# Retuned convolution tap split, reordered layer-norm steps, per-chunk waits before the down projections, and a restructured final norm and store

A Trainium2 kernel in raw Bass, reviewed for correctness before it was run.

## The reference

~~~python
import jax, jax.numpy as jnp
from jax import lax
import numpy as np
D_MODEL = 1024
BATCH = 1
SEQ = 256
DEPTH = 2
DEC_BATCH = 1
DEC_SEQ = 512
PAST_LEN = 128
N_MIXERS = 2
D_FF = 2816
FFN_RESIDUAL_WEIGHT = 0.5
CONV_WIDTH = 31
CONV_HALF = CONV_WIDTH // 2
N_HEADS = 8
QK_NOPE_DIM = 128
QK_ROPE_DIM = 64
V_HEAD_DIM = 128
Q_LORA_RANK = 384
KV_LORA_RANK = 256
ROPE_THETA = 10000.0
Q_BLOCK = 128
NORM_EPS = 1e-6
kernel_name = 'hybrid_conformer_mla_encoder'
def rms_norm(x, g):
    xf = x.astype(jnp.float32)
    y = xf * lax.rsqrt(jnp.mean(xf * xf, axis=-1, keepdims=True) + NORM_EPS)
    return (y * g.astype(jnp.float32)).astype(x.dtype)
def layer_norm(x, g, b):
    xf = x.astype(jnp.float32)
    mu = jnp.mean(xf, axis=-1, keepdims=True)
    var = jnp.mean(jnp.square(xf - mu), axis=-1, keepdims=True)
    y = (xf - mu) * lax.rsqrt(var + NORM_EPS)
    return (y * g.astype(jnp.float32) + b.astype(jnp.float32)).astype(x.dtype)
def swiglu(x, w_gate, w_up, w_down):
    return (jax.nn.silu(x @ w_gate) * (x @ w_up)) @ w_down
def conv_module(x, w_pw1, b_pw1, w_dw, b_dw, ln_g, ln_b, w_pw2, b_pw2):
    h = x @ w_pw1 + b_pw1
    h = h[..., :D_MODEL] * jax.nn.sigmoid(h[..., D_MODEL:])
    h = lax.conv_general_dilated(
        h, w_dw[:, None, :], window_strides=(1,), padding=[(CONV_HALF, CONV_HALF)],
        dimension_numbers=('NWC', 'WIO', 'NWC'), feature_group_count=D_MODEL) + b_dw
    h = jax.nn.silu(layer_norm(h, ln_g, ln_b))
    return h @ w_pw2 + b_pw2
def rope_tables(seq):
    pos = jnp.arange(seq, dtype=jnp.float32)
    inv_freq = ROPE_THETA ** (-jnp.arange(0, QK_ROPE_DIM, 2, dtype=jnp.float32) / QK_ROPE_DIM)
    ang = pos[:, None] * inv_freq[None, :]
    return jnp.cos(ang), jnp.sin(ang)
def apply_rope(x, cos, sin):
    half = QK_ROPE_DIM // 2
    x1, x2 = x[..., :half], x[..., half:]
    out = jnp.concatenate([x1 * cos - x2 * sin, x2 * cos + x1 * sin], axis=-1)
    return out.astype(x.dtype)
def mla(x, w_dq, q_norm_g, w_uq, w_dkv, kv_norm_g, w_uk, w_uv, w_o):
    B, S, _ = x.shape
    cos, sin = rope_tables(S)
    c_q = rms_norm(x @ w_dq, q_norm_g)
    q = (c_q @ w_uq).reshape(B, S, N_HEADS, QK_NOPE_DIM + QK_ROPE_DIM)
    q_nope = q[..., :QK_NOPE_DIM]
    q_rope = apply_rope(q[..., QK_NOPE_DIM:], cos[:, None, :], sin[:, None, :])
    kv_a = x @ w_dkv
    c_kv = rms_norm(kv_a[..., :KV_LORA_RANK], kv_norm_g)
    k_rope = apply_rope(kv_a[..., KV_LORA_RANK:], cos, sin)
    k_nope = (c_kv @ w_uk).reshape(B, S, N_HEADS, QK_NOPE_DIM)
    v = (c_kv @ w_uv).reshape(B, S, N_HEADS, V_HEAD_DIM)
    scale = (QK_NOPE_DIM + QK_ROPE_DIM) ** -0.5
    n_blk = S // Q_BLOCK
    qn_blocks = q_nope.reshape(B, n_blk, Q_BLOCK, N_HEADS, QK_NOPE_DIM).transpose(1, 0, 2, 3, 4)
    qr_blocks = q_rope.reshape(B, n_blk, Q_BLOCK, N_HEADS, QK_ROPE_DIM).transpose(1, 0, 2, 3, 4)
    def attend(blk):
        qn, qr = blk
        s = (jnp.einsum('bqhd,bkhd->bhqk', qn, k_nope, preferred_element_type=jnp.float32)
             + jnp.einsum('bqhr,bkr->bhqk', qr, k_rope, preferred_element_type=jnp.float32))
        p = jax.nn.softmax(s * scale, axis=-1).astype(v.dtype)
        return jnp.einsum('bhqk,bkhd->bqhd', p, v)
    o = lax.map(attend, (qn_blocks, qr_blocks))
    o = o.transpose(1, 0, 2, 3, 4).reshape(B, S, N_HEADS * V_HEAD_DIM)
    return o @ w_o
def encoder_layer(x, ffn1, mix_pre_g, mixer_fn, mixer_params, mix_post_g, ffn2):
    pre1, wg1, wu1, wd1, post1 = ffn1
    x = x + FFN_RESIDUAL_WEIGHT * rms_norm(swiglu(rms_norm(x, pre1), wg1, wu1, wd1), post1)
    x = x + rms_norm(mixer_fn(rms_norm(x, mix_pre_g), *mixer_params), mix_post_g)
    pre2, wg2, wu2, wd2, post2 = ffn2
    x = x + FFN_RESIDUAL_WEIGHT * rms_norm(swiglu(rms_norm(x, pre2), wg2, wu2, wd2), post2)
    return x
def setup_inputs(seed: int = 0) -> dict:
    key = jax.random.key(seed)
    ks = iter(jax.random.split(key, 64))
    def w(shape, fan_in):
        return jax.random.normal(next(ks), shape, jnp.float32) * fan_in ** -0.5
    def g(n):
        return 1.0 + 0.01 * jax.random.normal(next(ks), (n,), jnp.float32)
    def b(n):
        return 0.01 * jax.random.normal(next(ks), (n,), jnp.float32)
    p = {}
    p['x_prompt'] = jax.random.normal(next(ks), (BATCH, SEQ, D_MODEL), jnp.float32)
    p['x_sample'] = jax.random.normal(next(ks), (DEC_BATCH, DEC_SEQ, D_MODEL), jnp.float32)
    def add_ffn(prefix):
        p[prefix + '_pre_g'] = g(D_MODEL)
        p[prefix + '_w_gate'] = w((D_MODEL, D_FF), D_MODEL)
        p[prefix + '_w_up'] = w((D_MODEL, D_FF), D_MODEL)
        p[prefix + '_w_down'] = w((D_FF, D_MODEL), D_FF)
        p[prefix + '_post_g'] = g(D_MODEL)
    add_ffn('l0_ffn1')
    p['l0_mix_pre_g'] = g(D_MODEL)
    p['l0_conv_w_pw1'] = w((D_MODEL, 2 * D_MODEL), D_MODEL)
    p['l0_conv_b_pw1'] = b(2 * D_MODEL)
    p['l0_conv_w_dw'] = w((CONV_WIDTH, D_MODEL), CONV_WIDTH)
    p['l0_conv_b_dw'] = b(D_MODEL)
    p['l0_conv_ln_g'] = g(D_MODEL)
    p['l0_conv_ln_b'] = b(D_MODEL)
    p['l0_conv_w_pw2'] = w((D_MODEL, D_MODEL), D_MODEL)
    p['l0_conv_b_pw2'] = b(D_MODEL)
    p['l0_mix_post_g'] = g(D_MODEL)
    add_ffn('l0_ffn2')
    add_ffn('l1_ffn1')
    p['l1_mix_pre_g'] = g(D_MODEL)
    p['l1_mla_w_dq'] = w((D_MODEL, Q_LORA_RANK), D_MODEL)
    p['l1_mla_q_norm_g'] = g(Q_LORA_RANK)
    p['l1_mla_w_uq'] = w((Q_LORA_RANK, N_HEADS * (QK_NOPE_DIM + QK_ROPE_DIM)), Q_LORA_RANK)
    p['l1_mla_w_dkv'] = w((D_MODEL, KV_LORA_RANK + QK_ROPE_DIM), D_MODEL)
    p['l1_mla_kv_norm_g'] = g(KV_LORA_RANK)
    p['l1_mla_w_uk'] = w((KV_LORA_RANK, N_HEADS * QK_NOPE_DIM), KV_LORA_RANK)
    p['l1_mla_w_uv'] = w((KV_LORA_RANK, N_HEADS * V_HEAD_DIM), KV_LORA_RANK)
    p['l1_mla_w_o'] = w((N_HEADS * V_HEAD_DIM, D_MODEL), N_HEADS * V_HEAD_DIM)
    p['l1_mix_post_g'] = g(D_MODEL)
    add_ffn('l1_ffn2')
    return p
def reference(x_prompt, x_sample,
              l0_ffn1_pre_g, l0_ffn1_w_gate, l0_ffn1_w_up, l0_ffn1_w_down, l0_ffn1_post_g,
              l0_mix_pre_g, l0_conv_w_pw1, l0_conv_b_pw1, l0_conv_w_dw, l0_conv_b_dw,
              l0_conv_ln_g, l0_conv_ln_b, l0_conv_w_pw2, l0_conv_b_pw2, l0_mix_post_g,
              l0_ffn2_pre_g, l0_ffn2_w_gate, l0_ffn2_w_up, l0_ffn2_w_down, l0_ffn2_post_g,
              l1_ffn1_pre_g, l1_ffn1_w_gate, l1_ffn1_w_up, l1_ffn1_w_down, l1_ffn1_post_g,
              l1_mix_pre_g, l1_mla_w_dq, l1_mla_q_norm_g, l1_mla_w_uq, l1_mla_w_dkv,
              l1_mla_kv_norm_g, l1_mla_w_uk, l1_mla_w_uv, l1_mla_w_o, l1_mix_post_g,
              l1_ffn2_pre_g, l1_ffn2_w_gate, l1_ffn2_w_up, l1_ffn2_w_down, l1_ffn2_post_g):
    layers = (
        ((l0_ffn1_pre_g, l0_ffn1_w_gate, l0_ffn1_w_up, l0_ffn1_w_down, l0_ffn1_post_g),
         l0_mix_pre_g,
         (l0_conv_w_pw1, l0_conv_b_pw1, l0_conv_w_dw, l0_conv_b_dw,
          l0_conv_ln_g, l0_conv_ln_b, l0_conv_w_pw2, l0_conv_b_pw2),
         l0_mix_post_g,
         (l0_ffn2_pre_g, l0_ffn2_w_gate, l0_ffn2_w_up, l0_ffn2_w_down, l0_ffn2_post_g)),
        ((l1_ffn1_pre_g, l1_ffn1_w_gate, l1_ffn1_w_up, l1_ffn1_w_down, l1_ffn1_post_g),
         l1_mix_pre_g,
         (l1_mla_w_dq, l1_mla_q_norm_g, l1_mla_w_uq, l1_mla_w_dkv,
          l1_mla_kv_norm_g, l1_mla_w_uk, l1_mla_w_uv, l1_mla_w_o),
         l1_mix_post_g,
         (l1_ffn2_pre_g, l1_ffn2_w_gate, l1_ffn2_w_up, l1_ffn2_w_down, l1_ffn2_post_g)),
    )
    mixers = (conv_module, mla)
    def trunk(x):
        for i in range(DEPTH):
            ffn1, mix_pre_g, mixer_params, mix_post_g, ffn2 = layers[i]
            x = encoder_layer(x, ffn1, mix_pre_g, mixers[i % N_MIXERS], mixer_params, mix_post_g, ffn2)
        return x
    y_prompt = trunk(x_prompt)
    y_sample = trunk(x_sample)
    return (y_prompt, y_sample)
_drawn_inputs = setup_inputs
def setup_inputs(seed=0):
    import zlib
    import numpy as np
    out = dict(_drawn_inputs(seed))
    spreads = {}
    factors = {'l0_ffn1_pre_g': 7.749,
     'l0_ffn1_post_g': 8.0,
     'l0_mix_pre_g': 7.321,
     'l0_conv_b_pw1': 4.33,
     'l0_conv_ln_g': 5.233,
     'l0_conv_ln_b': 4.063,
     'l0_mix_post_g': 7.168,
     'l0_ffn2_pre_g': 8.0,
     'l0_ffn2_post_g': 8.0,
     'l1_ffn1_pre_g': 8.0,
     'l1_ffn1_post_g': 8.0,
     'l1_mix_pre_g': 8.0,
     'l1_mla_q_norm_g': 8.0,
     'l1_mla_kv_norm_g': 8.0,
     'l1_mix_post_g': 64.0,
     'l1_ffn2_pre_g': 64.0,
     'l1_ffn2_post_g': 64.0,
     'l0_conv_b_dw': 4.219,
     'l0_conv_b_pw2': 3.575}
    for name, (base, spread) in spreads.items():
        noise = np.random.default_rng([zlib.crc32(name.encode()), seed]).standard_normal(out[name].shape)
        drawn = base * np.exp(spread * noise) if base else spread * noise
        out[name] = __import__('jax').numpy.asarray(drawn.astype(out[name].dtype))
    for name, factor in factors.items():
        out[name] = (out[name] * factor).astype(out[name].dtype)
    return out
~~~

## The kernel before

This version passed the check below.

Parts that the change does not touch are left out, as marked.

~~~python
from contextlib import ExitStack
import concourse.bass as bass
from concourse import mybir
F32 = mybir.dt.float32
F32R = mybir.dt.float32r
I32 = mybir.dt.int32
ALU = mybir.AluOpType
ACT = mybir.ActivationFunctionType
AX_X = mybir.AxisListType.X
P = 128
D_MODEL = 1024
KT = D_MODEL // P
D_FF = 2816
PROMPT, SAMPLE = 256, 512
TOK = PROMPT + SAMPLE
TILES = TOK // P
HALF = TOK // 2
WIDE = 512
EPS = 1e-6
SUBS = ("ffn", "conv", "ffn", "ffn", "mla", "ffn")
CHUNKS = D_FF // P
FFN_BLOCKS = ((0, 4), (4, 2), (6, 4), (10, 4), (14, 4), (18, 4))
PLAIN = 4
FFNS = [b for b, kind in enumerate(SUBS) if kind == "ffn"]
ROW_BLOCKS = ((0, 4), (4, 4))
TAPS = 31
PE_TAPS = (0, 4, 4, 4, 5, 6, 8, 11)
POOL_TAPS = (9, 9, 9, 9, 8, 8, 8, 7)
DVE_TAPS = [TAPS - p - g for p, g in zip(PE_TAPS, POOL_TAPS)]
CHAINED = [sum(DVE_TAPS[:c]) for c in range(9)]
PRODUCTS = [sum(POOL_TAPS[:c]) for c in range(9)]
POOLED = [sum(g - 1 for g in POOL_TAPS[:c]) for c in range(9)]
PAD = TAPS // 2
SEG = PROMPT + 2 * PAD
PADDED = SEG + SAMPLE + 2 * PAD
CONV_OUT = PADDED - 2 * PAD
PART = CONV_OUT // 2
CIN_SLOTS = 4
HEADS = 8
NOPE, ROPE, VDIM = 128, 64, 128
Q_RANK, KV_RANK = 384, 256
QT, KVT = Q_RANK // P, KV_RANK // P
LAT = QT + KVT + 1
KV_COLS = KV_RANK + ROPE
PAIRS = HEADS // 2
SCALE = float(NOPE + ROPE) ** -0.5
KEYS = SAMPLE // P
QK = 6 * HEADS
SEED = float(0x5F3759DF - (1 << 31))
ROOT_GAIN = 1024.0 / 27.0
# ... lines 51 to 56 left out
RING = 8
MLA_SLOTS = (0, 1, 2, 3, 4, 5, 6, 7, 0, 1, 2, 3, 0, 1, 2, 3, 0, 1, 2, 4, 5, 6, 7)
DQ, LATENT_W = 0, 4
QN_UNIT, KV_UNIT = (3, 9, 11, 13), (8, 10, 12, 14)
# ... lines 61 to 91 left out
UNITS = len(SLOT)
LOADS = [sum(SLOT[i] == SLOT[u] and LOADED[i] for i in range(u + 1)) for u in range(UNITS)]
WHERE = [sum(LOADED[:u]) for u in range(UNITS)]
TASKS = []
# ... lines 96 to 105 left out
VEC = {}
# ... lines 107 to 110 left out
VECS = _col
PRE_ROW, POST_ROW, PW2_ROW, Q_ROW, KV_ROW, ROWS = 0, 6, 12, 13, 14, 15
PRODUCTS7 = (("A11", "B11"), ("S2", "T2"), ("A12", "B21"), ("S3", "T3"), ("S1", "T1"), ("A22", "T4"), ("S4", "B22"))
PAIR_UNIT = {"B11": (0, 0), "B21": (0, 1), "T3": (1, 0), "B22": (1, 1), "T1": (2, 0), "T2": (2, 1), "T4": (3, 0)}
PAIR_BANKS = ((0, 1, 2), (3, 6, 7))
PAIR_OUT = ((2, 2, 0, 1), (4, 5, 1, 0), (5, 6, 0, 0), (6, 7, 1, 1))
SUM_STEPS = [(1, "h"), (1, "l"), (1, "s"), (3, "h"), (3, "l"), (3, "s"), (1, "p"), (2, "h"),
             (2, "l"), (2, "s"), (3, "p"), (2, "p"), (4, "h"), (4, "l"), (4, "s"), (4, "p")]
SUMS_BEHIND = {2: (0,), 3: (1, 2), 4: (3, 4, 5), 5: (6, 7, 8), 6: (9, 10, 11), 9: (12,), 12: (13,), 15: (14,), 18: (15,)}
SUMS_READY = {i: SUM_STEPS.index((i, "p")) + 1 for i in range(1, 5)}
LAST_BANKS = (4, 5, 0, 1, 4, 5, 0, 1, 2, 3, 4, 5)
# ... lines 122 to 125 left out
Q_KEYS = [(0, PROMPT) if t < 2 else (PROMPT, SAMPLE) for t in range(TILES)]
# ... lines 127 to 164 left out
def plan():
# ... lines 166 to 177 left out
    def number_ups(b, order):
        for c, half in order:
            s.q[b, c, half] = len(s.q)
    def down(b, n, t, h, j):
        c0, nc = blocks(b)[n]
        d = len(s.d)
# ... lines 184 to 197 left out
        for i in range(7):
            s.weights(until=u + (0, 2, 2, 2, 2, 3, 3)[i])
            s.add(2.08, "pair", b, c, g, i, m)
            for k, last in ((0, 2), (2, 4), (3, 5), (1, 6)):
                if i == last:
                    s.free(u + k, "pair", 7 * m + i + 1)
            if (c, g, i) == (CHUNKS - 2, 1, 3):
                s.add(0, "reload", b)
            s.weights()
    def last_down(b):
        n = len(blocks(b)) - 1
        more = b + 1 < len(SUBS)
        for t in range(TILES + 1):
            if more and t >= 2:
                s.add(0, "x_square", b + 1, t - 2)
            if t >= 1:
                s.add(0, "gain", b, t - 1)
            for h in range(2):
                if t < TILES:
                    down(b, n, t, h, 2 * t + h)
                if more and t == TILES - 1 and h == 0:
                    turn(b + 1, 2)
            if t < TILES:
                s.add(0, "square", b, t)
            if more and t >= 2:
                s.add(0, "norms", b, t - 1)
            elif t >= 1:
                s.add(0, "post", b, t - 1)
            if more and t in (3, 4):
                turn(b + 1, t - 3)
    def turn(b, t):
        s.add(0.9, "turn", b, t)
        if SUBS[b] == "ffn" and b > 0:
            s.add(0, "spill", b, t)
    def convolution(b):
        dve = pool = s.clock
        at_d, at_p, inputs = [0, 0], [0, 0], [0]
        tapped, added = {0: 0.0, KT - 1: 0.0}, {}
        def splits(**until):
            nonlocal pool
            before_ = s.split
# ... lines 239 to 320 left out
    for b, kind in enumerate(SUBS):
# ... lines 322 to 346 left out
                                s.add(0, "block_sum", b, k)
            last_down(b)
        elif kind == "conv":
            first = [(c, half) for half in range(2) for c in range(2)]
            rest = [(c, half) for c in range(2, KT) for half in range(2)]
            number_ups(b, first + rest)
            opening(b, first[:2])
            convolution(b)
            s.weights(until=row_unit(b, 7))
            for t in range(3):
                s.add(0.9, "stats", t)
            s.add(0.9, "back", 0)
            s.add(0.9, "back", 1)
            s.add(0.9, "stats", 3)
            for t in range(TILES):
                for h in range(2):
                    down(b, 0, t, h, 2 * t + h)
                if t + 2 < TILES:
                    s.add(0.9, "back", t + 2)
                if t + 4 < TILES:
                    s.add(0.9, "stats", t + 4)
            last_down(b)
        else:
            q_parts = iter(range(TILES))
            kv_parts = iter(range(TILES))
            def lat_turn(which, t):
                s.lat_turn[which, t] = len(s.lat_turn)
                s.add(0.35, "lat_turn", which, t)
            def latent(which):
                t = next(q_parts if which == "q" else kv_parts)
# ... lines 377 to 446 left out
def trunk(nc, x_in, weights, vectors, rows, rope_in, ident_in, y_out, x_kept):
    work = plan()
    with ExitStack() as ctx:
        place, spot = [(nc.sbuf_base + 31) // 32 * 32], {}
        def sbuf(name, shape, dt=F32):
# ... lines 452 to 456 left out
            return nc.alloc_sbuf_tensor_at(name, shape, dt, offset=spot[name])
        def over(name, shape, offset, dt=F32):
            return nc.alloc_sbuf_tensor_at(name, shape, dt, offset=offset)
        def sem(name):
            return ctx.enter_context(nc.semaphore(name))
# ... lines 462 to 479 left out
        spare = (place[0] + 31) // 32 * 32
        room = nc.sbuf_usable_end - spare
        block_bytes = 2 * 4 * HALF * 4
        sums = {1: over("sum1", [P, 2, 4, HALF], spare, F32R), 2: over("sum2", [P, 2, 4, HALF], spot["x"], F32R),
                3: over("sum3", [P, 2, 4, HALF], spot["x"] + block_bytes, F32R), 4: xn[:, :, 0:4, 0:HALF]}
        raw_sums = {i: over(f"raw_sum{i}", [P, 2, 4, HALF], at) for i, at in (
            (1, spare), (2, spot["x"]), (3, spot["x"] + block_bytes))}
        raw_sums[4] = over("raw_sum4", [P, 2, KT, TOK], spot["xn"])[:, :, 0:4, 0:HALF]
        first_p, r_sum, u_sum = (over(n, [P, HALF], spare + block_bytes + i * HALF * 4)
                                 for i, n in enumerate(("first_p", "r_sum", "u_sum")))
        gates = [act_out[:, 0, 0:HALF], act_out[:, 1, 0:HALF], junk[:, 0:HALF], junk[:, WIDE:WIDE + HALF]]
        assert room >= block_bytes + 3 * HALF * 4, room
        cin = over("cin", [P, CIN_SLOTS, D_MODEL], spot["y"])
        co = over("co", [P, KT, TOK], spot["hid"])
        pacc = over("pacc", [P, 2, CONV_OUT], spare)
        tap_w = over("tap_w", [P, 2, max(PE_TAPS), P], spare + (2 * CONV_OUT * 4 + 31) // 32 * 32)
        tap_out = [t[:, 0:CONV_OUT] for t in (y[:, 4, :], y[:, 5, :], junk)]
        xh = over("xh", [P, 2, D_MODEL], spare)
        zs = over("zs", [P, 2, KT, P], spare + 2 * D_MODEL * 4)
        lat_tok = over("lat_tok", [P, TILES, Q_RANK + KV_RANK], spare)
        lat = over("lat", [P, 2, LAT, TOK], spot["y"], F32R)
        lat_g = over("lat_g", [P, Q_RANK + KV_RANK], spot["hid"] + 4 * TOK * 4)
        qn = over("qn", [P, 2, 2, TOK], spot["hid"] + 4 * TOK * 4, F32R)
        kn = over("kn", [P, 2, 2, TOK], spot["w_hi"] + 4 * D_MODEL * 4, F32R)
        val = over("val", [P, 2, 2, TILES, VDIM], spot["w_stage"] + 4 * D_MODEL * 4, F32R)
        qr7 = [over("qr7_hi", [P, TOK], spot["g_pre"], F32R), over("qr7_lo", [P, TOK], spot["junk"], F32R)]
        probs = over("probs", [P, 3, SAMPLE], spare)
# ... lines 507 to 512 left out
        ps = ctx.enter_context(nc.psum_tensor("ps", [P, 8, WIDE], F32))
# ... lines 514 to 544 left out
        def cols(half):
            return slice(half * HALF, (half + 1) * HALF)
        def toks(t):
            return slice(t * P, (t + 1) * P)
        def half_row(h):
            return slice(h * WIDE, (h + 1) * WIDE)
        def v(name, k):
            return vec[:, VEC[name] + k:VEC[name] + k + 1]
        def norm_no(b, t):
            return b * TILES + t
        key_tok = [act_out.rearrange("p a n -> p (a n)")[:, t * P:(t + 1) * P] for t in range(TILES)]
# ... lines 556 to 582 left out
        def wait_free(engine, u):
# ... lines 584 to 588 left out
            elif what == "out":
                engine.wait_ge(out_full, n)
            elif what == "pair":
                engine.wait_ge(pair_full, n)
# ... lines 593 to 618 left out
        LN_BANKS = (0, 2, 6)
        block = ctx.enter_context(nc.Block())
        @block.sync
        def _(sp):
            def row(to, n, loaded):
                sp.dma_start(to, rows[n:n + 1, :].broadcast_to([P, D_MODEL])).then_inc(loaded, 16)
            def load(u):
                sp.dma_start(w_stage[:, SLOT[u], :], weights[WHERE[u]]).then_inc(w_loaded[SLOT[u]], 16)
            def load_x(t):
                sp.dma_start(x[:, t, :], x_in[toks(t), :]).then_inc(x_loaded[t], 16)
            load_x(0)
            row(g_pre[:, :], PRE_ROW, pre_loaded)
            sp.dma_start(ident[:, :], ident_in).then_inc(ident_loaded, 16)
            load_x(1)
            load_x(2)
# ... lines 634 to 642 left out
            row(g_post[:, :], POST_ROW, post_loaded)
            sp.dma_start(vec[:, :], vectors).then_inc(vec_loaded, 16)
            sp.dma_start(rope[:, :, :, :], rope_in).then_inc(rope_loaded, 16)
            load(6)
            load(7)
            for u in [i for i in range(RING, UNITS) if LOADED[i]]:
                for b, kind in enumerate(SUBS):
                    middle = UNIT0[b] + (KV_UNIT[1] if kind == "mla" else 9)
                    if u == middle and b > 0:
                        sp.wait_ge(y_gain, TILES * b)
                        row(g_post[:, :], POST_ROW + b, post_loaded)
                    if u == middle and kind != "mla" and b + 1 < len(SUBS):
                        sp.wait_ge(xn_ready, TILES * (b + 1))
                        row(g_pre[:, :], PW2_ROW if kind == "conv" else PRE_ROW + b + 1, pre_loaded)
                if u == UNIT0[2]:
                    sp.wait_ge(y_done, work.out_start[1] + 2 * TILES)
                    row(g_pre[:, :], PRE_ROW + 2, pre_loaded)
                if u == UNIT0[4] + LATENT_W:
                    sp.wait_ge(out_full, work.out_end[3])
                    sp.dma_start(lat_g[:, 0:Q_RANK], rows[Q_ROW:Q_ROW + 1, 0:Q_RANK].broadcast_to([P, Q_RANK])
                                 ).then_inc(lat_g_loaded, 16)
                    sp.dma_start(lat_g[:, Q_RANK:], rows[KV_ROW:KV_ROW + 1, 0:KV_RANK].broadcast_to([P, KV_RANK])
                                 ).then_inc(lat_g_loaded, 16)
                wait_free(sp, u)
                if u == row_unit(4, 4):
                    row(g_pre[:, :], PRE_ROW + 5, pre_loaded)
                load(u)
            for t in range(TILES):
                sp.wait_ge(x_done, norm_no(5, t) + 1)
                sp.dma_start(y_out[toks(t), :], x[:, t, :]).then_inc(stored, 16)
            sp.wait_ge(stored, 16 * TILES)
        @block.gpsimd
        def _(pool):
            done = [0, 0]
            for kind, *at in work.steps:
                if kind == "split":
                    done[0] += 1
                elif kind == "rope_q" and at[0] < 4:
                    done[1] += 4
                if kind == "rope_q" and at[0] < 4:
                    pool.wait_ge(lat_full, 2 * TILES)
                    if at[0] == 3:
                        pool.wait_ge(lat_done, 2 * TILES)
# ... lines 686 to 705 left out
                    n, (b1, b2, t12, t4) = 4 * SUM_NO[u], [w_stage[:, SLOT[u + i], :] for i in range(4)]
                    for i in range(2):
                        pool.wait_ge(w_loaded[SLOT[u + i]], 16 * LOADS[u + i])
                        wait_free(pool, u + 2 + i)
                    pool.tensor_tensor(t12[:, 0:WIDE], b2[:, 0:WIDE], b1[:, 0:WIDE], ALU.subtract).then_inc(w_sum, 1)
                    pool.wait_ge(w_sum, n + 1)
                    pool.tensor_tensor(t12[:, WIDE:], b2[:, WIDE:], t12[:, 0:WIDE], ALU.subtract).then_inc(w_sum, 1)
                    pool.tensor_tensor(b2[:, 0:WIDE], b2[:, WIDE:], b2[:, 0:WIDE], ALU.subtract).then_inc(w_sum, 1)
                    pool.wait_ge(w_sum, n + 2)
                    pool.tensor_tensor(t4[:, 0:WIDE], b1[:, WIDE:], t12[:, WIDE:], ALU.subtract).then_inc(w_sum, 1)
                elif kind == "gain":
                    b, t = at
                    if t > 0:
                        pool.wait_ge(x_done, norm_no(b, t))
                    pool.wait_ge(y_sq, 2 * norm_no(b, t) + 2)
                    if t == 0:
                        pool.wait_ge(post_loaded, 16 * (b + 1))
                    pool.tensor_tensor(y[:, t, :], y[:, t, :], g_post[:, :], ALU.mult).then_inc(y_gain, 1)
                elif kind == "product":
                    c, k = at
                    if k > 0:
                        n = PRODUCTS[c] + k
                        pool.wait_ge(product_done, n + 1)
                        if k == 1 and c >= 2:
                            pool.wait_ge(conv_done, c - 1)
                        if k > 1:
                            pool.wait_ge(pool_added, POOLED[c] + k - 1)
                        so_far = tap_out[(n - 1) % 3] if k == 1 else pacc[:, c % 2, :]
                        pool.tensor_tensor(pacc[:, c % 2, :], so_far, tap_out[n % 3], ALU.add).then_inc(pool_added, 1)
                elif kind == "back":
                    t, = at
                    for i in range(2):
# ... lines 738 to 742 left out
        def _(pe):
# ... lines 744 to 753 left out
            def up(b, c, half, part, q):
                bank, u, r = 2 * (q % 2), column_unit(b, c), q - work.up_start[b]
                if part == 0:
                    pe.wait_ge(w_split, u + 2)
                    pe.wait_ge(turn_done, 2 * norm_no(b, 3 * half + 3))
                    if r < 2:
                        if b > 0:
                            pe.wait_ge(y_done, work.out_end[b - 1] - 4 + 2 * r)
                    else:
                        pe.wait_ge(up_done, q - 1)
                for k in range(4 * part, 4 * part + 4):
                    for g in range(2):
# ... lines 766 to 769 left out
            def winograd(b, c, g, i, m):
                u, (a, w) = UNIT["pair", b, c, g, 0], PRODUCTS7[i]
                unit_, column = PAIR_UNIT[w]
                if i == 0:
                    pe.wait_ge(pair_done if g else gate_done, 4 * (m // 2))
                pe.wait_ge(w_split, u + (1, 3, 3, 3, 3, 4, 4)[i])
                if a[0] == "S":
# ... lines 777 to 779 left out
                elif i == 5 and g:
                    pe.wait_ge(pair_done, 4 * (m // 2) + 1)
                elif i >= 4:
                    pe.wait_ge(pair_sum, 7 * m + i - 3)
                for k in range(4):
                    mm = mm3(ps[:, PAIR_BANKS[g][i % 3], 0:HALF], unit(u + unit_, column * WIDE + k * P, P),
                             [input_block(a, j, k) for j in range(2)], k == 0, k == 3)
                mm.then_inc(pair_full, 1)
            def down(b, n, t, h, j, d):
                c0, nc_ = blocks(b)[n]
                last = n == len(blocks(b)) - 1
                if SUBS[b] == "ffn":
                    if t == 0 and (h == 0 or not last):
                        pe.wait_ge(w_split, row_unit(b, c0 + nc_ - 1, 1 if last else h) + 1)
                    if t in (0, 3) and h == 0:
                        if n == 0:
                            pe.wait_ge(up_done, work.q[b, PLAIN - 1, t // 3] + 1)
                        else:
                            pe.wait_ge(pair_done, 4 * (work.pairs[b, c0 + nc_ - 2, 1] // 2) + (3 if t == 0 else 4))
                elif j == 0:
                    pe.wait_ge(w_split, row_unit(b, c0 + nc_ - 1) + 1)
                if SUBS[b] == "ffn":
                    pass
                elif SUBS[b] == "conv":
                    pe.wait_ge(ln_done, 2 * t + n + 1)
                else:
                    pe.wait_ge(o_done, 3 * (c0 + nc_ - 1) + t // 2 + 1)
                if not last:
                    if d >= 2:
                        pe.wait_ge(y_done, d - 1)
                elif j < 2:
                    pe.wait_ge(y_done, d - 1)
                elif 4 <= j < 8:
                    pe.wait_ge(y_done, d - 3)
                elif j >= 10:
                    pe.wait_ge(y_done, d - 5)
                for k in range(nc_):
                    if SUBS[b] == "ffn":
                        src, w = both(hid, k, toks(t)), unit(row_unit(b, c0 + k, h), k % 2 * WIDE, WIDE)
                    else:
                        src, w = both(xn, c0 + k, toks(t)), unit(row_unit(b, c0 + k), h * WIDE, WIDE)
                    mm = mm3(ps[:, out_bank(last, j), :], src, w, k == 0, k == nc_ - 1)
                mm.then_inc(out_full, 1)
            def turn(b, t):
                no = norm_no(b, t)
                pe.wait_ge(xn_ready, no + 1)
                for i in range(2):
                    if t in (2, 4) and b > 0:
                        pe.wait_ge(y_done, work.out_end[b - 1] - (2 if t == 2 else 0))
                    elif t in (0, 1) and no > 0:
                        pe.wait_ge(turn_done, 2 * (no - 1) + i + 1)
# ... lines 831 to 836 left out
            def taps(c):
                pe.wait_ge(pads, 3 * min(c + 1, CIN_SLOTS))
                pe.wait_ge(up_done, work.q[1, c, 1] + 1)
                pe.wait_ge(tap_w_ready, c)
                if c >= 2:
                    pe.wait_ge(conv_done, c - 1)
                else:
                    pe.wait_ge(turn_done, 2 * norm_no(2, 0))
                for i in range(PE_TAPS[c]):
                    at = tap_in(c, TAPS - PE_TAPS[c] + i)
# ... lines 847 to 849 left out
                mm.then_inc(taps_full, 1)
            def stats(t):
                base = LN_BANKS[t % 3]
                pe.wait_ge(conv_done, KT)
# ... lines 854 to 857 left out
                mm.then_inc(ln_full, 1)
            def back(t):
                base = LN_BANKS[t % 3]
                for i in range(2):
# ... lines 862 to 866 left out
            def latent(which, t, i):
                pe.wait_ge(turn_done, 2 * norm_no(4, t + 1))
                pe.wait_ge(w_split, UNIT0[4] + (3 if which == "q" else 7))
                if i < 4:
                    pe.wait_ge(y_done, work.out_end[3] - 5 + i)
                else:
                    pe.wait_ge(lat_done, i - 3)
# ... lines 874 to 878 left out
            def lat_turn(which, t):
                pe.wait_ge(lat_done, work.lat[which, t] + 1)
                if t == 0:
                    pe.wait_ge(turn_done, 2 * norm_no(4, 5))
                else:
                    pe.wait_ge(lat_turned, work.lat_turn[which, t - 1] + 1)
                bank, c0 = (4, 0) if which == "q" else (5, Q_RANK)
                for k in range(3):
# ... lines 887 to 889 left out
            def rope_q(t):
                pe.wait_ge(lat_turned, work.lat_turn["q", t] + 1)
                pe.wait_ge(w_split, UNIT0[4] + 8)
                if t < 2:
# ... lines 894 to 908 left out
            def proj(h, i):
                no, bank, p, e = 6 * h + i, i % 2, h // 2, h % 2 * P
                if no < 2:
                    pe.wait_ge(lat_done, 9 + no)
                    pe.wait_ge(lat_turned, work.lat_turn["q", 3 * no + 2] + 1)
                else:
                    pe.wait_ge(proj_done, no - 1)
# ... lines 916 to 1005 left out
        def _(act):
# ... lines 1007 to 1013 left out
            def up(b, c, half, part, q):
# ... lines 1015 to 1018 left out
                if SUBS[b] == "conv":
                    if q - work.up_start[b] >= 2:
                        act.wait_ge(up_done, q - 1)
                    act.activation(act_out[:, q % 2, 0:HALF], ps[:, bank + 1, 0:HALF], ACT.Sigmoid,
                                   bias=v("b_pw1", KT + c)).then_inc(act_done, 1)
# ... lines 1024 to 1052 left out
            def spill(b, t):
                act.wait_ge(xn_ready, norm_no(b, t) + 1)
                act.dma_start(x_kept[toks(t), :], x[:, t, :]).then_inc(spilled, 16)
            def reload(b):
                act.wait_ge(pair_full, 7 * work.pairs[b, CHUNKS - 2, 1] + 4)
                for t in range(TILES):
                    act.dma_start(x[:, t, :], (x_kept if b > 0 else x_in)[toks(t), :]).then_inc(x_loaded[t], 16)
            squares = [(x_loaded[0], 0)]
            def squared(ins, done, n):
                ins.then_inc(done, 1)
                squares[0] = (done, n)
            def square(b, t):
                for h in range(2):
                    act.wait_ge(y_done, work.out_end[b] - 2 * (TILES - t) + h + 1)
                    act.wait_ge(*squares[0])
                    squared(act.activation(junk[:, half_row(h)], y[:, t, half_row(h)], ACT.Square,
# ... lines 1069 to 1081 left out
            def x_square(b, t):
                act.wait_ge(x_done, norm_no(b - 1, t) + 1)
                square_x(b, t)
            def turn(b, t):
                for i in range(2):
                    act.wait_ge(turn_full, 2 * norm_no(b, t) + i + 1)
                    act.activation(xn[:, 0, 4 * i:4 * i + 4, toks(t)], ps[:, turn_bank(t) + i, :].rearrange(
                        "p (a n) -> p a n", a=4), ACT.Copy).then_inc(turn_hi, 1)
# ... lines 1090 to 1096 left out
            def product(c, k):
                n = PRODUCTS[c] + k
                act.wait_ge(up_done, work.q[1, c, 1] + 1)
                act.wait_ge(*squares[0])
                if n >= 3:
                    c_ = max(i for i in range(KT) if PRODUCTS[i] <= n - 3)
                    act.wait_ge(pool_added, POOLED[c_] + max(n - 3 - PRODUCTS[c_], 1))
                act.activation(tap_out[n % 3], tap_in(c, DVE_TAPS[c] + k), ACT.Copy,
                               scale=v("w_dw", c * TAPS + DVE_TAPS[c] + k)).then_inc(product_done, 1)
            def back(t):
                base = LN_BANKS[t % 3]
                for i in range(2):
# ... lines 1109 to 1124 left out
            def lat_turn(which, t):
                k0, bank = (0, 4) if which == "q" else (QT, 5)
                act.wait_ge(lat_turn_full, work.lat_turn[which, t] + 1)
                act.activation(lat[:, 0, k0:k0 + 3, toks(t)], ps[:, bank, 0:3 * P].rearrange(
                    "p (a n) -> p a n", a=3), ACT.Copy).then_inc(lat_hi, 1)
# ... lines 1130 to 1147 left out
            def score(n):
# ... lines 1149 to 1152 left out
                act.activation(probs[:, n % 3, 0:nk], ps[:, 2 + n % 2, 0:nk], ACT.Exp, bias=soft[:, 1, n % 3:n % 3 + 1],
                               scale=SCALE, accum_out=soft[:, 2, n % 3:n % 3 + 1]).then_inc(s_exp, 1)
            def probs_turn(n):
                nt, j = Q_KEYS[n % 6][1] // P, n // 2
# ... lines 1157 to 1161 left out
            def value(j):
                act.wait_ge(pv_full, j + 1)
                q0 = j % 3 * 2 * P
                act.activation(xn[:, 0, j // 3, q0:q0 + 2 * P], ps[:, 6 + j % 2, 0:2 * P], ACT.Copy).then_inc(o_hi, 1)
            vec_waited = False
            for kind, *at in work.steps:
                if kind == "up" and SUBS[at[0]] == "conv" and not vec_waited:
                    act.wait_ge(vec_loaded, 16)
                    vec_waited = True
# ... lines 1171 to 1215 left out
        def _(dve):
# ... lines 1217 to 1220 left out
            def inverse_root(c):
# ... lines 1222 to 1233 left out
                dve.wait_ge(newton, steps[0])
            def columns(which, t):
                return [stat[:, which, t, i:i + 1] for i in range(8)]
            def take(b, c, half, q):
# ... lines 1238 to 1242 left out
                dve.tensor_tensor(hid[:, 1, c - c0, cols(half)], up_ps, hid[:, 0, c - c0, cols(half)].bitcast(F32),
                                  ALU.subtract).then_inc(up_done, 1)
            def winograd(b, c, g, i, m):
                no = m // 2
# ... lines 1247 to 1257 left out
                def low(o):
                    if g:
# ... lines 1260 to 1262 left out
                        dve.tensor_tensor(hid[:, 1, at_, cols(half)], out_of(o), hid[:, 0, at_, cols(half)].bitcast(F32),
                                          ALU.subtract).then_inc(pair_done, 1)
                if i == 6:
                    low(2)
# ... lines 1267 to 1294 left out
            def block_sum(b, n):
                i, part = SUM_STEPS[n]
                f = FFNS.index(b)
                if (i, part) == (4, "h"):
                    dve.wait_ge(up_full, work.q[b, PLAIN - 1, 0] + 1)
                if (i, part) == (3, "h") and f > 0:
                    dve.wait_ge(spilled, 16 * TILES * f)
# ... lines 1302 to 1306 left out
                dve.tensor_tensor(out, one, two, op).then_inc(sum_step, 1)
            def down(b, n, t, h, j, d):
                last = n == len(blocks(b)) - 1
                src, dst = ps[:, out_bank(last, j), :], y[:, t, half_row(h)]
                dve.wait_ge(out_full, d + 1)
                if n > 0:
                    dve.tensor_tensor(dst, dst, src, ALU.add).then_inc(y_done, 1)
                elif SUBS[b] == "conv":
                    dve.wait_ge(pre_loaded, 48)
                    dve.tensor_tensor(dst, src, g_pre[:, half_row(h)], ALU.add).then_inc(y_done, 1)
                else:
                    dve.tensor_copy(dst, src).then_inc(y_done, 1)
            def add_scaled(b, t, r):
                dve.wait_ge(y_gain, norm_no(b, t) + 1)
                if SUBS[b] == "ffn":
                    dve.wait_ge(x_loaded[t], 16 * (FFNS.index(b) + 2))
                dve.scalar_tensor_tensor(x[:, t, :], y[:, t, :], r, x[:, t, :], ALU.mult, ALU.add
                                         ).then_inc(x_done, 1)
            def scale_next(b, t, r):
                if t == 0:
                    dve.wait_ge(pre_loaded, 16 * (b + 1 + (b > 1)))
                dve.scalar_tensor_tensor(y[:, t, :], x[:, t, :], r, g_pre[:, :], ALU.mult, ALU.mult
                                         ).then_inc(xn_ready, 1)
            def post(b, t):
                c = columns(0, t)
                dve.wait_ge(y_sq, 2 * norm_no(b, t) + 2)
                stepped(dve.tensor_scalar(c[2], c[0], c[1], root_eps(factor(b)), ALU.add, ALU.add))
                inverse_root(c)
                add_scaled(b, t, c[7])
            def pre(b, t):
                c = columns(1, t)
                dve.wait_ge(x_sq, norm_no(b, t) + 1)
                stepped(dve.tensor_scalar(c[2], c[0], root_eps(), None, ALU.add))
                inverse_root(c)
                scale_next(b, t, c[7])
            def norms(b, t):
                post_c, pre_c = columns(0, t), columns(1, t - 1)
                v_, y0, h_, p_, y1, r_ = (pair[:, t % 2, i, :] for i in range(6))
                dve.wait_ge(y_sq, 2 * norm_no(b, t) + 2)
                stepped(dve.tensor_scalar(v_[:, 0:1], post_c[0], post_c[1], root_eps(factor(b)), ALU.add, ALU.add))
                dve.wait_ge(x_sq, norm_no(b + 1, t - 1) + 1)
                stepped(dve.tensor_scalar(v_[:, 1:2], pre_c[0], root_eps(), None, ALU.add))
                dve.wait_ge(newton, steps[0])
# ... lines 1350 to 1367 left out
            def turn(b, t):
                for i in range(2):
                    dve.wait_ge(turn_hi, 2 * norm_no(b, t) + i + 1)
                    dst = [xn[:, j, 4 * i:4 * i + 4, toks(t)] for j in range(2)]
                    dve.tensor_tensor(dst[1], ps[:, turn_bank(t) + i, :].rearrange("p (a n) -> p a n", a=4),
                                      dst[0].bitcast(F32), ALU.subtract).then_inc(turn_done, 1)
            def glu(b, c, half, q):
# ... lines 1375 to 1381 left out
                for f, t, to in spans:
                    ins = dve.scalar_tensor_tensor(cin[:, slot, to:to + t - f], ps[:, 2 * (q % 2), f:t], v("b_pw1", c),
                                                   act_out[:, q % 2, f:t], ALU.add, ALU.mult)
                ins.then_inc(up_done, 1)
            def chain(c, j):
                w = v("w_dw", c * TAPS + j)
                if j == 0:
                    dve.wait_ge(pads, 3 * min(c + 1, CIN_SLOTS))
                    dve.wait_ge(up_done, work.q[1, c, 1] + 1)
                    if c == 0:
                        dve.wait_ge(y_done, work.out_end[0])
                    elif c < KT - 1:
                        dve.wait_ge(taps_full, c)
# ... lines 1395 to 1402 left out
            def convolved(c):
# ... lines 1404 to 1417 left out
                ins.then_inc(conv_done, 1)
            def stats(t):
                base, c = LN_BANKS[t % 3], columns(0, t)
                dve.wait_ge(ln_full, t + 1)
# ... lines 1422 to 1461 left out
            def lat_turn(which, t):
                k0, bank = (0, 4) if which == "q" else (QT, 5)
                dve.wait_ge(lat_hi, work.lat_turn[which, t] + 1)
                dve.tensor_tensor(lat[:, 1, k0:k0 + 3, toks(t)], ps[:, bank, 0:3 * P].rearrange("p (a n) -> p a n", a=3),
                                  lat[:, 0, k0:k0 + 3, toks(t)].bitcast(F32), ALU.subtract).then_inc(lat_turned, 1)
            def rope_q(t):
                at = ROPE // 2
# ... lines 1469 to 1518 left out
            def value(j):
                q0 = j % 3 * 2 * P
                dve.wait_ge(o_hi, j + 1)
                dve.tensor_tensor(xn[:, 1, j // 3, q0:q0 + 2 * P], ps[:, 6 + j % 2, 0:2 * P],
                                  xn[:, 0, j // 3, q0:q0 + 2 * P].bitcast(F32), ALU.subtract).then_inc(o_done, 1)
            waited = [False, False]
            for kind, *at in work.steps:
                if kind == "glu" and not waited[0]:
                    dve.wait_ge(vec_loaded, 16)
                    waited[0] = True
                if kind == "latent" and not waited[1]:
                    dve.wait_ge(rope_loaded, 16)
                    waited[1] = True
                if kind == "take":
                    take(*at)
                elif kind == "pair":
                    winograd(*at)
                elif kind == "block_sum":
                    block_sum(*at)
                elif kind == "down":
                    down(*at)
                elif kind == "post":
                    post(*at)
                elif kind == "pre":
                    pre(*at)
                elif kind == "norms":
                    norms(*at)
                elif kind == "turn":
                    turn(*at)
                elif kind == "glu":
                    glu(*at)
                elif kind == "chain":
                    chain(*at)
                elif kind == "convolved":
                    convolved(*at)
                elif kind == "stats":
                    stats(*at)
                elif kind == "latent":
# ... lines 1557 to 1573 left out
WEIGHT_SETS = (("ffn", "l0_ffn1_"), ("conv", "l0_conv_"), ("ffn", "l0_ffn2_"),
               ("ffn", "l1_ffn1_"), ("mla", "l1_mla_"), ("ffn", "l1_ffn2_"))
PRE = ("l0_ffn1_pre_g", "l0_mix_pre_g", "l0_ffn2_pre_g", "l1_ffn1_pre_g", "l1_mix_pre_g", "l1_ffn2_pre_g")
POST = tuple(n.replace("_pre_", "_post_") for n in PRE)
def kernel(**inputs):
# ... lines 1579 to 1589 left out
    def tiles(w):
        return w.reshape(-1, P, w.shape[1]).transpose(1, 0, 2)
    def columns(w, c):
        put(tiles(w[:, c * P:(c + 1) * P]))
    for kind, pre in WEIGHT_SETS:
# ... lines 1595 to 1655 left out
    args = [nc.dram_tensor(n, t.shape, F32, kind="ExternalInput").ap() for n, t in arrays.items()]
    out = nc.dram_tensor("y_out", (TOK, D_MODEL), F32, kind="ExternalOutput").ap()
    kept = nc.dram_tensor("x_kept", (TOK, D_MODEL), F32, kind="Internal").ap()
# ... lines 1659 to 1662 left out
~~~

## The change

The change shortens idle stretches. It moves three taps of the last channel tile from the vector engine to the GpSimd path, and it starts the first convolution down projection before the second layer-norm turn-back. The FFN down projections now wait chunk by chunk for their hidden operand instead of for the whole block. In the last sub-layer the inverse root is split from the scaling, and the last tile's gain is computed into a spare buffer while its squares are still being summed. That last tile is then scaled and stored in two halves, so the tail of the kernel overlaps better.

~~~diff
--- before.py
+++ after.py
@@ -24,9 +24,9 @@
 FFNS = [b for b, kind in enumerate(SUBS) if kind == "ffn"]
 ROW_BLOCKS = ((0, 4), (4, 4))
 TAPS = 31
 PE_TAPS = (0, 4, 4, 4, 5, 6, 8, 11)
-POOL_TAPS = (9, 9, 9, 9, 8, 8, 8, 7)
+POOL_TAPS = (9, 9, 9, 9, 8, 8, 8, 10)
 DVE_TAPS = [TAPS - p - g for p, g in zip(PE_TAPS, POOL_TAPS)]
 CHAINED = [sum(DVE_TAPS[:c]) for c in range(9)]
 PRODUCTS = [sum(POOL_TAPS[:c]) for c in range(9)]
 POOLED = [sum(g - 1 for g in POOL_TAPS[:c]) for c in range(9)]
@@ -206,25 +206,42 @@
             s.weights()
     def last_down(b):
         n = len(blocks(b)) - 1
         more = b + 1 < len(SUBS)
+        if not more:
+            for t in range(TILES + 1):
+                if t >= 1:
+                    if t < TILES:
+                        s.add(0, "gain", b, t - 1)
+                    s.add(0, "root", b, t - 1)
+                if t < TILES:
+                    down(b, n, t, 0, 2 * t)
+                if t == TILES - 1:
+                    s.add(0, "last_gain", b, 0)
+                    s.add(0, "last_gain", b, 1)
+                if t >= 1:
+                    s.add(0, "scale", b, t - 1)
+                if t < TILES:
+                    down(b, n, t, 1, 2 * t + 1)
+                    s.add(0, "square", b, t)
+            return
         for t in range(TILES + 1):
-            if more and t >= 2:
+            if t >= 2:
                 s.add(0, "x_square", b + 1, t - 2)
             if t >= 1:
                 s.add(0, "gain", b, t - 1)
             for h in range(2):
                 if t < TILES:
                     down(b, n, t, h, 2 * t + h)
-                if more and t == TILES - 1 and h == 0:
+                if t == TILES - 1 and h == 0:
                     turn(b + 1, 2)
             if t < TILES:
                 s.add(0, "square", b, t)
-            if more and t >= 2:
+            if t >= 2:
                 s.add(0, "norms", b, t - 1)
-            elif t >= 1:
+            elif t == 1:
                 s.add(0, "post", b, t - 1)
-            if more and t in (3, 4):
+            if t in (3, 4):
                 turn(b + 1, t - 3)
     def turn(b, t):
         s.add(0.9, "turn", b, t)
         if SUBS[b] == "ffn" and b > 0:
@@ -355,13 +372,15 @@
             s.weights(until=row_unit(b, 7))
             for t in range(3):
                 s.add(0.9, "stats", t)
             s.add(0.9, "back", 0)
-            s.add(0.9, "back", 1)
-            s.add(0.9, "stats", 3)
             for t in range(TILES):
                 for h in range(2):
                     down(b, 0, t, h, 2 * t + h)
+                    if t == 0 and h == 0:
+                        s.add(0.9, "back", 1)
+                if t == 0:
+                    s.add(0.9, "stats", 3)
                 if t + 2 < TILES:
                     s.add(0.9, "back", t + 2)
                 if t + 4 < TILES:
                     s.add(0.9, "stats", t + 4)
@@ -488,8 +507,9 @@
         first_p, r_sum, u_sum = (over(n, [P, HALF], spare + block_bytes + i * HALF * 4)
                                  for i, n in enumerate(("first_p", "r_sum", "u_sum")))
         gates = [act_out[:, 0, 0:HALF], act_out[:, 1, 0:HALF], junk[:, 0:HALF], junk[:, WIDE:WIDE + HALF]]
         assert room >= block_bytes + 3 * HALF * 4, room
+        y_gained = over("y_gained", [P, D_MODEL], spot["xn"])
         cin = over("cin", [P, CIN_SLOTS, D_MODEL], spot["y"])
         co = over("co", [P, KT, TOK], spot["hid"])
         pacc = over("pacc", [P, 2, CONV_OUT], spare)
         tap_w = over("tap_w", [P, 2, max(PE_TAPS), P], spare + (2 * CONV_OUT * 4 + 31) // 32 * 32)
@@ -666,12 +686,15 @@
                 wait_free(sp, u)
                 if u == row_unit(4, 4):
                     row(g_pre[:, :], PRE_ROW + 5, pre_loaded)
                 load(u)
-            for t in range(TILES):
+            for t in range(TILES - 1):
                 sp.wait_ge(x_done, norm_no(5, t) + 1)
                 sp.dma_start(y_out[toks(t), :], x[:, t, :]).then_inc(stored, 16)
-            sp.wait_ge(stored, 16 * TILES)
+            for h in range(2):
+                sp.wait_ge(x_done, norm_no(5, TILES - 1) + 1 + h)
+                sp.dma_start(y_out[toks(TILES - 1), half_row(h)], x[:, TILES - 1, half_row(h)]).then_inc(stored, 16)
+            sp.wait_ge(stored, 16 * (TILES + 1))
         @block.gpsimd
         def _(pool):
             done = [0, 0]
             for kind, *at in work.steps:
@@ -714,14 +737,20 @@
                     pool.wait_ge(w_sum, n + 2)
                     pool.tensor_tensor(t4[:, 0:WIDE], b1[:, WIDE:], t12[:, WIDE:], ALU.subtract).then_inc(w_sum, 1)
                 elif kind == "gain":
                     b, t = at
-                    if t > 0:
+                    if t > 0 and b + 1 < len(SUBS):
                         pool.wait_ge(x_done, norm_no(b, t))
                     pool.wait_ge(y_sq, 2 * norm_no(b, t) + 2)
                     if t == 0:
                         pool.wait_ge(post_loaded, 16 * (b + 1))
                     pool.tensor_tensor(y[:, t, :], y[:, t, :], g_post[:, :], ALU.mult).then_inc(y_gain, 1)
+                elif kind == "last_gain":
+                    b, h = at
+                    pool.wait_ge(y_done, work.out_end[b] - 1 + h)
+                    pool.wait_ge(out_full, work.out_end[b])
+                    pool.tensor_tensor(y_gained[:, half_row(h)], y[:, TILES - 1, half_row(h)], g_post[:, half_row(h)],
+                                       ALU.mult).then_inc(y_gain, 1)
                 elif kind == "product":
                     c, k = at
                     if k > 0:
                         n = PRODUCTS[c] + k
@@ -790,13 +819,8 @@
                 last = n == len(blocks(b)) - 1
                 if SUBS[b] == "ffn":
                     if t == 0 and (h == 0 or not last):
                         pe.wait_ge(w_split, row_unit(b, c0 + nc_ - 1, 1 if last else h) + 1)
-                    if t in (0, 3) and h == 0:
-                        if n == 0:
-                            pe.wait_ge(up_done, work.q[b, PLAIN - 1, t // 3] + 1)
-                        else:
-                            pe.wait_ge(pair_done, 4 * (work.pairs[b, c0 + nc_ - 2, 1] // 2) + (3 if t == 0 else 4))
                 elif j == 0:
                     pe.wait_ge(w_split, row_unit(b, c0 + nc_ - 1) + 1)
                 if SUBS[b] == "ffn":
                     pass
@@ -813,8 +837,13 @@
                     pe.wait_ge(y_done, d - 3)
                 elif j >= 10:
                     pe.wait_ge(y_done, d - 5)
                 for k in range(nc_):
+                    if SUBS[b] == "ffn" and t in (0, 3) and h == 0:
+                        if n == 0:
+                            pe.wait_ge(up_done, work.q[b, k, t // 3] + 1)
+                        elif k % 2 == 0:
+                            pe.wait_ge(pair_done, 4 * (work.pairs[b, c0 + k, 1] // 2) + (3 if t == 0 else 4))
                     if SUBS[b] == "ffn":
                         src, w = both(hid, k, toks(t)), unit(row_unit(b, c0 + k, h), k % 2 * WIDE, WIDE)
                     else:
                         src, w = both(xn, c0 + k, toks(t)), unit(row_unit(b, c0 + k), h * WIDE, WIDE)
@@ -1326,14 +1355,25 @@
                 if t == 0:
                     dve.wait_ge(pre_loaded, 16 * (b + 1 + (b > 1)))
                 dve.scalar_tensor_tensor(y[:, t, :], x[:, t, :], r, g_pre[:, :], ALU.mult, ALU.mult
                                          ).then_inc(xn_ready, 1)
-            def post(b, t):
+            def root(b, t):
                 c = columns(0, t)
                 dve.wait_ge(y_sq, 2 * norm_no(b, t) + 2)
                 stepped(dve.tensor_scalar(c[2], c[0], c[1], root_eps(factor(b)), ALU.add, ALU.add))
                 inverse_root(c)
-                add_scaled(b, t, c[7])
+            def scale(b, t):
+                r = columns(0, t)[7]
+                if t < TILES - 1:
+                    add_scaled(b, t, r)
+                    return
+                for h in range(2):
+                    dve.wait_ge(y_gain, norm_no(b, t) + 1 + h)
+                    dve.scalar_tensor_tensor(x[:, t, half_row(h)], y_gained[:, half_row(h)], r, x[:, t, half_row(h)],
+                                             ALU.mult, ALU.add).then_inc(x_done, 1)
+            def post(b, t):
+                root(b, t)
+                add_scaled(b, t, columns(0, t)[7])
             def pre(b, t):
                 c = columns(1, t)
                 dve.wait_ge(x_sq, norm_no(b, t) + 1)
                 stepped(dve.tensor_scalar(c[2], c[0], root_eps(), None, ALU.add))
@@ -1538,8 +1578,12 @@
                 elif kind == "down":
                     down(*at)
                 elif kind == "post":
                     post(*at)
+                elif kind == "root":
+                    root(*at)
+                elif kind == "scale":
+                    scale(*at)
                 elif kind == "pre":
                     pre(*at)
                 elif kind == "norms":
                     norms(*at)
~~~

## The check

The check is the build for the chip, then a run in the instruction-level simulator with its race detector on. The run must end, and the outputs must be finite and agree with the reference within bounds. The ways it can end:

A. it passes
B. a data race: two accesses to the same memory (SBUF, PSUM or DRAM) that nothing orders, a PSUM bank conflict among them
C. a semaphore race: a wait that different increments can meet, or an increment or clear that is not ordered with a wait and can change what the wait sees
D. deadlock or hang: instructions wait on each other for ever, whether the build finds the cycle, the simulator stops, or the run times out
E. NaN or inf turns up in an output or on the way
F. wrong values: finite, but they differ from the reference by more than the check allows
G. a read of memory that was never written or still holds another tile's data, or an access out of bounds
H. the build refuses the kernel: no space, an operand or instruction that the hardware rules do not allow, or a check of the builder such as low-precision accumulation
I. the chip stops the program with an error

## The review, before the run

**Final sub-layer, x tile 5 (least trusted).** During an FFN, `x` is overlaid by `sum2` and `sum3`. `sum3` starts 12288 bytes into `x` and is 12288 bytes long, so it covers tile 5, which is bytes 20480 to 24576.

The residual comes back through `reload(b)`. The Activation queue issues six DMAs, each ending in `.then_inc(x_loaded[t], 16)`, one semaphore per tile. `x_loaded[t]` gets 16 from the first load and 16 from each reload at b = 0, 2, 3, 5, so it reaches 80.

The old path went through `add_scaled`, which waits `x_loaded[t], 16 * (FFNS.index(b) + 2)`, that is 80 for b = 5. The new `scale` still calls `add_scaled` for t = 0 to 4.

For t = 5 it has its own loop. That loop waits only on `y_gain, norm_no(b, t) + 1 + h`, then reads and writes `x[:, t, half_row(h)]`. No `x_loaded[5]` wait remains.

Other routes to that order:
- `root` waits on `y_sq`, which comes from Activation squares of `y`.
- `last_gain` waits on `y_done` and `out_full`.
- Activation waits on `pair_full` before issuing the DMA, which orders its start but not its landing.
- Waits on `x_loaded[0..4]` concern other DMAs, and tile 5 is the last one issued. The Trainium skill, "DMA: Bandwidth & Descriptors", also says completion is not FIFO per issuing engine.

So the DMA write of x tile 5 and the vector engine's read and write of it are unordered. The data will probably have landed in simulated time, so values may be right, but a happens-before detector should report it.

**`y_gained` over `xn`.** GpSimd writes it after `out_full` reaches `work.out_end[b]`. Tensor-engine order puts all its `xn` reads before that. Earlier vector and Activation accesses to `xn` precede those matmuls through existing waits. Safe.

**`y` tile 5.** `last_gain` waits `y_done` at out_end − 1 + h, which covers that half's last add. It writes another buffer, so the concurrent square only shares a read. Safe.

**`y_gain`, `x_done`, `stored`.** The final counts are 30 + 5 + 2 = 37 for `y_gain` and 37 for `x_done`. SP waits 31 to 35, then 36 and 37. `stored` gets 7 × 16 = 112 and waits 16 × 7. Each of `y_gain` and `x_done` has one producing engine. Safe.

**Dropped `x_done` wait in `gain`.** `y_sq` still orders the in-place write after the square, and nothing writes `y` there later. Safe.

**Deadlock at the tail.** Scale 4 needs gain 4, which precedes both last gains on GpSimd. The last gains need down j = 11, which needs only `y_done` at d − 5. There is no cycle.

**Per-chunk down waits.** Block 0 waits on q[b, k, half] for each k. Pair blocks start at even k, and every c0 + k is a pair start. Counts 3 and 4 of `pair_done` cover halves 0 and 1 in `PAIR_OUT` order. By the end of group j = 0 the old condition holds again, before banks 0 and 1 are used at j = 2. Bank 4 against the turns relies on second-half ups having waited for `turn_done`; the omitted plan should place those first.

**Convolution reorder.** Down (0,0) needs `ln_done` 1 from back 0. Stats 3 reuses bank 0 after back 0 and should reuse the second `xh` slot after back 1. Both still precede it. Down order and `y_done` numbering are unchanged.

**Taps.** Tile 7 has 10 + 10 + 11 = 31. The prefix tables and weight offsets derive from the tuples, so no tap is lost or doubled. Numerics change only in summation order.

**Build.** `y_gained` takes no new space, and shapes match at 128 × 512 per half.

Chances: A 9%, B 82%, C 2%, D 3%, E 0.5%, F 1.5%, G 1%, H 0.5%, I 0.5%.

Forecast: B.

## The result

The version failed with a data race.

~~~text
RaceCondition: Single-core race (core 0)
READ(x_49) without proper synchronization with prior op WRITE(x_49) that updates x_loaded5 to 80, but this READ only waited on x_loaded5 >= 64. The prior op is SDMA packets on HWDGE queue of Activation (qActDynamicHW) engines 0,1,2,3,4,5,6,7,8,9,10,11,12,13,14,15 (#41 on engine 0).
Prior Instruction I-23066 : ACT DMACopy out=[dt.float32@x_49_set+5120:[[6144, 128], [1, 1024]]] in=[dt.float32@x_kept_set+655360:[[1024, 128], [1, 1024]]] queue=qActDynamicHW mode=Copy oob_is_err=True cce_op=AluOpType.bypass single_packet=False ant_dge_precooked=True  update:S[x_loaded5]+=16
Current Instruction I-28650 : DVE TensorScalarPtr wait:S[y_gain]>=36 out=[dt.float32@x_49_set+5120:[[6144, 128], [1, 512]]] in=[dt.float32@y_gained_77_set:[[1024, 128], [1, 512]], dt.float32@stat_63_set+47:[[96, 128], [1, 1]], dt.float32@x_49_set+5120:[[6144, 128], [1, 512]]] op0=AluOpType.mult reverse0=False op1=AluOpType.add reverse1=False apply_transpose=False is_tensor_scalar_addr=False is_scalar_tensor_tensor=True is_tensor_tensor_scan=False negate_second_output=False  update:S[x_done]++1
~~~

## The repair

A later version passed the same check. Against the failing version:

~~~diff
--- before.py
+++ after.py
@@ -741,19 +741,18 @@
                     if t > 0 and b + 1 < len(SUBS):
                         pool.wait_ge(x_done, norm_no(b, t))
                     pool.wait_ge(y_sq, 2 * norm_no(b, t) + 2)
                     if t == 0:
                         pool.wait_ge(post_loaded, 16 * (b + 1))
                     pool.tensor_tensor(y[:, t, :], y[:, t, :], g_post[:, :], ALU.mult).then_inc(y_gain, 1)
                 elif kind == "last_gain":
                     b, h = at
                     pool.wait_ge(y_done, work.out_end[b] - 1 + h)
-                    pool.wait_ge(out_full, work.out_end[b])
                     pool.tensor_tensor(y_gained[:, half_row(h)], y[:, TILES - 1, half_row(h)], g_post[:, half_row(h)],
                                        ALU.mult).then_inc(y_gain, 1)
                 elif kind == "product":
                     c, k = at
                     if k > 0:
                         n = PRODUCTS[c] + k
                         pool.wait_ge(product_done, n + 1)
                         if k == 1 and c >= 2:
                             pool.wait_ge(conv_done, c - 1)
@@ -1360,18 +1359,19 @@
                 c = columns(0, t)
                 dve.wait_ge(y_sq, 2 * norm_no(b, t) + 2)
                 stepped(dve.tensor_scalar(c[2], c[0], c[1], root_eps(factor(b)), ALU.add, ALU.add))
                 inverse_root(c)
             def scale(b, t):
                 r = columns(0, t)[7]
                 if t < TILES - 1:
                     add_scaled(b, t, r)
                     return
+                dve.wait_ge(x_loaded[t], 16 * (FFNS.index(b) + 2))
                 for h in range(2):
                     dve.wait_ge(y_gain, norm_no(b, t) + 1 + h)
                     dve.scalar_tensor_tensor(x[:, t, half_row(h)], y_gained[:, half_row(h)], r, x[:, t, half_row(h)],
                                              ALU.mult, ALU.add).then_inc(x_done, 1)
             def post(b, t):
                 root(b, t)
                 add_scaled(b, t, columns(0, t)[7])
             def pre(b, t):
                 c = columns(1, t)
~~~

## Which parts matter

Each of these was run through the same check:

- only the part of the repair at lines 750 to 750 (from `pool.wait_ge(out_full, work.out_end[b])`) of the failing version: failed with a data race, as before
- only the part of the repair at lines 1369 to 1369 (from `for h in range(2):`) of the failing version: passed the check

## Why

**The fault.** The change gave the last tile of the last sub-layer its own scaling loop and left one wait behind. Before the change, every tile of block 5 reached `add_scaled` through `post`. For an FFN, `add_scaled` executes `dve.wait_ge(x_loaded[t], 16 * (FFNS.index(b) + 2))` before it touches `x`.

The new `scale` still uses `add_scaled` for `t < TILES - 1`. For tile 5 it runs `for h in range(2):` with only `dve.wait_ge(y_gain, norm_no(b, t) + 1 + h)` before an instruction that reads and writes `x[:, t, half_row(h)]`.

**Why the wait matters.** During an FFN, `sum2` and `sum3` lie over `x`. `block_bytes` is 2 · 4 · 384 · 4 = 12288, so `sum3` covers bytes 12288 to 24576 of `x`. Tile 5 is bytes 20480 to 24576. `reload(b)` on the Activation queue then brings the residual back from `x_kept` (from `x_in` in block 0), adding 16 to `x_loaded[t]` for each tile.

**The arithmetic of the message.** `FFNS` is [0, 2, 3, 5].
- Block 3 has index 2, so its `add_scaled` waits for 16 · 4 = 64. This is the vector engine's last wait on `x_loaded5`, the "64" of the message.
- Block 5 has index 3. Its reload takes the semaphore to 80, and no wait for 80 is left.
- The writer's source offset 655360 is 640 · 1024, the first row of tile 5 in `x_kept`.
- The reader's offset 5120 is 5 · 1024 with 512 columns, and its wait `S[y_gain]>=36` is `norm_no(5, 5)` + 1 + 0 with `norm_no(5, 5)` = 35. It is therefore the trip h = 0.

**Why nothing else orders them.** The `y_gain` increment comes from `last_gain`, which waits on `y_done` and `out_full`. Neither depends on the reload having landed. The square sums that `root` waits for are taken from `y`. The Activation engine's wait on `pair_full` decides when the DMAs are issued, not when they finish. The waits for tiles 0 to 4 are on five other semaphores, and tile 5's reload is the last one issued.

**The repair.** The line `dve.wait_ge(x_loaded[t], 16 * (FFNS.index(b) + 2))` before the loop is the cure. Alone it passed the check. It waits for 80, the count reached only when the full 16 of the last reload of tile 5 has arrived. One wait before the loop covers both halves, because both follow it on the vector engine. It is a real cure: it puts back the order that the old path had, for the read and for the write over the same bytes.

Removing `pool.wait_ge(out_full, work.out_end[b])` has nothing to do with the fault. Alone it failed as before, and the kernel passes with or without it once the other wait is there. That wait was also not needed to protect `xn` under `y_gained`. The `y_done` wait stands behind matmuls of the last down projection, and the FFN's matmuls that read `xn` come earlier on the same engine.

**The rest of the change.** The tap split, the layer-norm reorder, the chunk-wise waits, the dropped `x_done` wait and the half-row stores all stayed in the single-part run that passed. None of them is a second failure under this check.

**Not settled.** No run shows whether the reload had landed when the read took place, so it is not known whether the failing version's values would have been right.

## On a chip

It could do harm on a chip: the vector engine could read bytes of `sum3` instead of the residual, or the late DMA could overwrite a finished result, because only the full semaphore count shows that a DMA has landed (the Trainium skill, "DMA: Bandwidth & Descriptors"). The code issues the reload before the last down projections, so the data may well arrive in time in most runs; no chip run is shown, and nothing printed says how often it would not.

## The review in hindsight

The review named the cause and chose the right letter. The deciding step was to compare the new loop with the helper it bypasses: "The new `scale` still calls `add_scaled` for t = 0 to 4", then "No `x_loaded[5]` wait remains." It gave the missing count as 80, as the tool did.

It then closed the other routes one by one: `root`, `last_gain`, the issue-side wait on `pair_full`, and the waits for the other tiles. That turned a missing line into a race, since a wait may be absent and still be implied by another.

Its argument for `y_gained` over `xn` rested on the `out_full` wait. The repaired version dropped that wait and still passed, so the argument was sound but leaned on a line that was not needed.

## What to carry to other kernels

When a change takes one trip out of a shared helper and writes it out by hand, list every wait inside the helper and find each again in the new code. A wait for a DMA is easily lost this way, because the remaining waits on the compute chain may say nothing about whether the transfer has landed. Where each tile has its own load semaphore, waits for the other tiles do not cover the one left out if its load is the last one issued, and a wait met in an earlier block is too low once the tile has been reloaded.
